# A change to a kernel

A Trainium2 kernel in Tile. Each change is traced through the code before it is run; then its result is given, and at the end why.

## The inputs

From the reference program:

~~~python
D_MODEL = 2048
BATCH = 1
SEQ = 512
DEPTH = 1
HEAD_DIM = 64
ATT_WIDTH = 1024
RWKV_WIDTH = 1024
MIX_WIDTH = ATT_WIDTH + RWKV_WIDTH
N_ATT_HEADS = ATT_WIDTH // HEAD_DIM
N_RWKV_HEADS = RWKV_WIDTH // HEAD_DIM
DIL_PATTERNS = ((128, 1), (512, 4), (2048, 16))
ATT_BLOCK = 128
ROPE_THETA = 10000.0
DECAY_LORA = 64
AAA_LORA = 64
GATE_LORA = 160
NORM_EPS = 1e-5
LNX_EPS = 64e-5
SHIFT_WIDTH = 3 * RWKV_WIDTH + DECAY_LORA + AAA_LORA + GATE_LORA
IN_WIDTH = 4 * ATT_WIDTH + SHIFT_WIDTH + RWKV_WIDTH
kernel_name = 'hymba_rwkv7_dilated_attention_hybrid'
_first_inputs = setup_inputs
_narrow_inputs = setup_inputs
~~~

The reference program's inputs, by name, type and shape:

~~~text
x: float32 [1, 512, 2048]
norm_g: float32 [1, 2048]
w_in: float32 [1, 2048, 8480]
shift_mu: float32 [1, 3360]
w0: float32 [1, 1024]
w2: float32 [1, 64, 1024]
a0: float32 [1, 1024]
a2: float32 [1, 64, 1024]
g2: float32 [1, 160, 1024]
k_k: float32 [1, 1024]
k_a: float32 [1, 1024]
r_k: float32 [1, 16, 64]
lnx_g: float32 [1, 1024]
lnx_b: float32 [1, 1024]
w_out: float32 [1, 2048, 2048]
final_g: float32 [2048]
~~~

## The kernel

This version passes the check below. Parts that the changes do not touch are left out, as marked.

~~~python
import math
from contextlib import ExitStack
import numpy as np
import concourse.bass as bass
import concourse.tile as tile
from concourse import mybir
from concourse.masks import make_identity
from concourse._compat import with_exitstack
F32 = mybir.dt.float32
F32R = mybir.dt.float32r
I32 = mybir.dt.int32
AF = mybir.ActivationFunctionType
ALU = mybir.AluOpType
AX = mybir.AxisListType
PSUM = bass.MemoryType.PSUM
DRAM = bass.MemoryType.DRAM
P = 128
T = 512
D = 2048
KT = D // P
NP = 8
C = 64
NCH = T // C
KAPPA = math.exp(-0.5)
EPS = 1e-5
LNX_EPS = 64e-5
VB = 352
PV = {}
# ... lines 29 to 33 left out
NPV = _o
class Model:
    def __init__(self):
        self.clock, self.ready, self.read = 0.0, {}, {}
    def after(self, outs, ins):
        t = 0.0
        for a in ins:
            t = max(t, self.ready.get(a.name, 0.0))
        for a in outs:
            t = max(t, self.ready.get(a.name, 0.0), self.read.get(a.name, 0.0))
        return t
    def done(self, t, outs, ins, latency):
        for a in ins:
            self.read[a.name] = max(self.read.get(a.name, 0.0), t)
        for a in outs:
            self.ready[a.name] = t + latency
class Engine:
    def __init__(self, model, eng, fixed, rate):
        self.model, self.eng, self.fixed, self.rate, self.busy = model, eng, fixed, rate, 0.0
    def cost(self, op, o, args):
        rate = self.rate
        if op == "reciprocal":
            rate = 0.0062
        elif op == "memset":
            return 0.04 + 0.0009 * math.prod(o.shape[1:])
        elif op in ("tensor_scalar", "tensor_copy") and self.fixed == 0.07:
            rate = 0.0006
        return self.fixed + rate * math.prod((args[0] if op == "tensor_reduce" else o).shape[1:])
    def __getattr__(self, op):
        fn = getattr(self.eng, op)
        def call(o, *args, **kw):
            m = self.model
            ins = [a for a in (*args, *kw.values()) if hasattr(a, "tensor")]
            start = max(self.busy, m.clock, m.after([o], ins))
            self.busy = start + self.cost(op, o, ins)
            m.done(self.busy, [o], ins, 0.12)
            return fn(o, *args, **kw)
        return call
    def when(self):
        return self.busy
class Tensor(Engine):
    def __init__(self, model, eng):
        super().__init__(model, eng, 0.0, 0.0)
        self.start = 0.0
    def __getattr__(self, op):
        fn = getattr(self.eng, op)
        def call(o, lhs, rhs, **kw):
            m = self.model
            rows = o.shape[0]
            load = rows * 0.00084
            passes = 2 if rhs.dtype != F32R and op == "matmul" else 1
            hold = math.prod(rhs.shape[1:]) * (1 if rhs.dtype == F32R else 2) / 2400
            if rows < P and o.offset >= 64 * 512:
                hold, passes = 0.02, 1
            w = max(m.after([], [lhs, rhs]), m.read.get(o.name, 0.0))
            for _ in range(passes):
                self.start = max(m.clock, self.start + load, w)
                m.clock = self.start + hold + 0.003
            m.done(m.clock, [o], [lhs, rhs], 0.2)
            return fn(o, lhs, rhs, **kw)
        return call
class Queue(Engine):
    def __init__(self, model, eng):
        super().__init__(model, eng, 0.47, 0.0)
    def dma_start(self, o, i):
        m = self.model
        self.busy = max(self.busy, m.clock, m.after([], [i]), m.read.get(o.name, 0.0)) + 0.47
        m.done(self.busy, [o], [i], 2.0 + math.prod(o.shape) / 90e3)
        return self.eng.dma_start(o, i)
@with_exitstack
def hymba_kernel(ctx: ExitStack, tc: tile.TileContext, xT, x, wa, wb, wo, pv, w2a2, g2, fg,
                 cst, rope, amask, bmask, out):
    nc = tc.nc
    ctx.enter_context(tc.manual_schedule())
    model = Model()
    V = Engine(model, nc.vector, 0.07, 0.00104)
    S = Engine(model, nc.scalar, 0.06, 0.00095)
    G = Engine(model, nc.gpsimd, 0.15, 0.0020)
    TE = Tensor(model, nc.tensor)
    Q = Queue(model, nc.sync)
    hp = ctx.enter_context(tc.tile_pool(name="hp", bufs=1))
    cp = ctx.enter_context(tc.tile_pool(name="cp", bufs=1))
    wp = ctx.enter_context(tc.tile_pool(name="wp", bufs=3))
    kp = ctx.enter_context(tc.tile_pool(name="kp", bufs=1))
    sp = ctx.enter_context(tc.tile_pool(name="sp", bufs=4))
    pm = ctx.enter_context(tc.tile_pool(name="pm", bufs=4, space=PSUM))
    pp = ctx.enter_context(tc.tile_pool(name="pp", bufs=4, space=PSUM))
    dp = ctx.enter_context(tc.tile_pool(name="dp", bufs=1, space=DRAM))
    K1N, K2N, K4N, RAWN, AHEAD = 6, 20, 9, 2, 2
    def k2(shape, name, dt=F32):
        return kp.tile(shape, dt, tag="k2", bufs=K2N, name=name)
    def k1(shape, name, dt=F32):
        return kp.tile(shape, dt, tag="k1", bufs=K1N, name=name)
    def k4(shape, name, dt=F32):
        return kp.tile(shape, dt, tag="k4", bufs=K4N, name=name)
    def ps(name, shape=(P, 512)):
        return pp.tile(list(shape), F32, tag="ps", name=name)
    def small(shape, name, bufs=12, dt=F32):
        return sp.tile(shape, dt, tag=f"s{shape[1]}", bufs=4 if shape[1] == 4 else bufs, name=name)
    pvt = cp.tile([P, NPV], F32, name="pvt")
    nc.scalar.dma_start(pvt, pv)
    def col(n, i):
        return pvt[:, PV[n] + i:PV[n] + i + 1]
    csts = cp.tile([P, 576], F32, name="csts")
    ident = csts[:, 0:128]
    qmask = csts[:, 128:192]
    fmask = csts[:, 192:320]
    gmask = [csts[:, 320:448], csts[:, 448:576]]
    bmt = cp.tile([P, 2 * P], F32, name="bmt")
    ones = k2([P, P], "ones")
    V.memset(ones, 1.0)
    bonesr = cp.tile([P, P], F32R, name="bonesr")
    hw0 = cp.tile([P, 16], F32, name="hw0")
    omu = cp.tile([P, 27], F32, name="omu")
    V.tensor_scalar(omu, pvt[:, 0:27], -1.0, 1.0, ALU.mult, ALU.add)
    warm = cp.tile([P, 1], F32, name="warm")
    S.activation(warm, ones[:, 0:1], AF.Tanh)
    hth, htl, normed = [], [], []
    rstd = cp.tile([P, T], F32, name="rstd")
    rtok = cp.tile([P, 4], F32, name="rtok")
    xt_b, xq_b, Lb = [], [], []
    def prologue():
        acc = k2([P, T], "acc")
        xs, sqs = [], []
        def load_x(k):
            xs.append(k2([P, T], f"xk{k}"))
            Q.dma_start(xs[k], xT[k])
        def square(k):
            if k == 0:
                sqs.append(xs[0])
                return
            sq = k2([P, T], f"xsq{k}")
            S.activation(sq, xs[k], AF.Square)
            G.tensor_tensor(acc, acc, sq, ALU.add)
        load_x(0)
        feed.load(0, 2)
        feed.load(1, 2)
        load_x(1)
        feed.load(0, 2)
        feed.load(1, 2)
        for k in range(KT):
            if k >= 2:
                load_x(k)
            if k in (6, 7):
                feed.load()
            hh = hp.tile([P, T], F32R, tag=f"hh{k}", name=f"hh{k}")
            hl = hp.tile([P, T], F32R, tag=f"hl{k}", name=f"hl{k}")
            S.activation(hh, xs[k], AF.Copy, scale=col("norm_g", k))
            V.scalar_tensor_tensor(hl, xs[k], col("norm_g", k), hh.bitcast(F32), ALU.mult, ALU.subtract)
            if k == 0:
                G.tensor_tensor(acc, xs[0], xs[0], ALU.mult)
            if k in (0, 2):
                feed.split(k // 2, 2, 0)
                feed.split(k // 2, 2, 1)
            if k >= 1:
                square(k)
            if k in (8, 9):
                feed.split(0)
                feed.split(1)
            hth.append(hh)
            htl.append(hl)
        Q.dma_start(csts, cst[:, 0:576])
        feed.load()
        feed.load()
        start(rms(acc), 0.916, acc)
        for i in range(2):
            xq_b.append(dp.tile([NCH, P, 32], F32, name=f"xq{i}"))
            xt_b.append(cp.tile([P, NCH, C], F32, name=f"xtf{i}"))
            Lb.append(cp.tile([P, NCH, P], F32, name=f"L{i}"))
        start(later(), 23.7)
    def later():
        bones = k2([P, P], "bones")
        Q.dma_start(bones, cst[:, 576:704])
        Q.dma_start(bmt, bmask)
        yield 1.59, bones
        V.tensor_copy(bonesr, bones)
        V.tensor_scalar(hw0, pvt[:, PV["w0"]:PV["w0"] + 16], 0.5, None, ALU.mult)
        for i in range(2):
            G.memset(xt_b[i], 0.0)
            G.tensor_copy(Lb[i][H[i], :, H[i]], ident[H[i], H[i]][:, None, :].to_broadcast([64, NCH, C]))
            yield 0.5, G
    def rms(acc):
        pr = ps("pr")
        for t in range(4):
            TE.matmul(pr[:, t:t + 1], acc[:, t * P:(t + 1) * P], ones[:, 0:1], start=True, stop=True)
        ms = small([P, 4], "ms")
        V.tensor_scalar(ms, pr[:, 0:4], 1.0 / D, EPS, ALU.mult, ALU.add)
        rs = yield from rsqrt(ms, "in")
        V.tensor_copy(rtok, rs)
        dg = k2([P, T], "dg")
        for t in range(4):
            V.tensor_scalar(dg[:, t * P:(t + 1) * P], ident, rtok[:, t:t + 1], None, ALU.mult)
        yield 1.266, dg
        prb = ps("prb")
        TE.matmul(prb, ones, dg, start=True, stop=True)
        V.tensor_copy(rstd, prb)
        normed.append(True)
    chunks = []
    extra = {3}
    class Feeder:
        def __init__(self):
            self.loaded = self.split_done = self.taken = 0
            self.raw, self.hl = {}, {}
        def load(self, i=None, nparts=1):
            part = 0
            if i is None:
                i = self.loaded
                if i >= len(chunks):
                    return
                self.loaded += 1
            elif i in self.raw:
                part = 1
            else:
                self.loaded += 1
            src, shape, name = chunks[i]
            n = shape[1] * shape[2]
            raw = self.raw.get(i) if part else wp.tile([P, 1024], F32, tag="raw", bufs=RAWN, name=f"raw{i}_{name}")
            dst = raw[:, :n].rearrange("p (a b) -> p a b", b=shape[2])
            w = shape[1] // nparts
            sl = slice(part * w, part * w + w)
            Q.dma_start(dst[:, sl, :], src[:, sl, :])
            self.raw[i] = raw
        def split(self, part, nparts=2, i=None):
            i = self.split_done if i is None else i
            if i >= len(chunks) or i not in self.raw:
                return
            src, shape, name = chunks[i]
            n = shape[1] * shape[2]
            if part == 0:
                if i in extra:
                    self.hl[i] = (k4([P, 1024], f"whi{i}", F32R), k4([P, 1024], f"wlo{i}", F32R))
                else:
                    self.hl[i] = (wp.tile([P, 1024], F32R, tag="whi", name=f"whi{i}"),
                                  wp.tile([P, 1024], F32R, tag="wlo", name=f"wlo{i}"))
            hi, lo = self.hl[i]
            sl = slice(part * n // nparts, (part + 1) * n // nparts)
            raw = self.raw[i]
            S.activation(hi[:, sl], raw[:, sl], AF.Copy)
            V.tensor_tensor(lo[:, sl], raw[:, sl], hi[:, sl].bitcast(F32), ALU.subtract)
            if part == nparts - 1:
                self.split_done += 1
                del self.raw[i]
        def get(self):
            i = self.taken
            self.taken += 1
            src, shape, name = chunks[i]
            n = shape[1] * shape[2]
            hi, lo = self.hl.pop(i)
            return (hi[:, :n].rearrange("p (a b) -> p a b", b=shape[2]),
                    lo[:, :n].rearrange("p (a b) -> p a b", b=shape[2]))
        def tick(self, j):
            if self.split_done < self.taken + AHEAD or self.split_done in extra:
                if j in (1, 3):
                    self.split(j // 2)
            if j == 4 and self.loaded < self.split_done + RAWN:
                self.load()
# ... lines 290 to 292 left out
    def wait_for(lat, *on):
        t = model.clock
        for x in on:
            t = max(t, x.when() if isinstance(x, Engine) else model.ready[x.name])
        return t + lat
    mark, credit, last, QUANT = [0.0], [0.0], [0.0], 0.18
    def pump():
        credit[0] = min(CAP, credit[0] + SHARE * (model.clock - mark[0]))
        mark[0] = model.clock
        if model.clock < last[0] + QUANT:
            return
        for s_ in sorted(sides, key=lambda s: (s[2], s[1])):
            while s_[1] <= model.clock and credit[0] > (-DEBT, 0, -99.0)[s_[2]]:
                t = model.clock
                try:
                    wait = next(s_[0])
# ... lines 309 to 311 left out
                finally:
                    credit[0] -= model.clock - t
                s_[1] = wait_for(*(wait if isinstance(wait, tuple) else (wait,)))
        if mark[0] != model.clock:
            last[0] = model.clock
        mark[0] = model.clock
    def first_evac(f, a):
        while not normed:
            yield 0.675
        f(a)
        yield 0.6
    def idle(us):
        model.clock += us
        pump()
    CAP, SHARE, DEBT = 0.8, 1.4, 2.4
    def start(gen, *wait, rank=1):
        sides.append([gen, wait_for(*(wait or (0.0,))), rank])
    def after(n, fn):
        deferred.append([n, fn])
    def step():
        for d_ in list(deferred):
            d_[0] -= 1
            if d_[0] <= 0:
                deferred.remove(d_)
                d_[1]()
        pump()
    items = []
    def add_a(nt, name, fn):
        for kc in range(2):
            chunks.append((wa[nt, :, kc * 8:kc * 8 + 8, :], (P, 8, P), name))
        items.append(("a", name, fn))
    def add_aa(nts, names, fns):
        for kc in range(2):
            for nt, name in zip(nts, names):
                chunks.append((wa[nt, :, kc * 8:kc * 8 + 8, :], (P, 8, P), name))
        items.append(("aa", names, fns))
    def add_v(b, fn):
        for kc in range(8):
            chunks.append((wb[b, :, kc * 2:kc * 2 + 2, :], (P, 2, VB), f"v{b}"))
        items.append(("v", b, fn))
    def add_o(nb, fn):
        for kc in range(8):
            chunks.append((wo[nb, :, kc * 2:kc * 2 + 2, :], (P, 2, 512), f"o{nb}"))
        items.append(("o", nb, fn))
    def add_half(nb, half, fn, last):
        for kc in range(4):
            if last:
                extra.add(len(chunks))
            chunks.append((wo[nb, :, kc * 4:kc * 4 + 4, half * 256:half * 256 + 256], (P, 4, 256), f"o{nb}{half}"))
        items.append(("t" if last else "h", nb, fn))
    def add_call(fn):
        items.append(("c", None, fn))
    def run_main():
        for kind, name, fn in items:
            if kind == "c":
                fn()
            elif kind == "a":
                acc_ps = pm.tile([P, T], F32, tag="mm", name=f"mm_{name}")
                for kc in range(2):
                    hi, lo = feed.get()
                    for kk in range(8):
                        k = kc * 8 + kk
                        TE.matmul(acc_ps, hi[:, kk, :], hth[k], start=(k == 0), stop=False)
                        step()
                        TE.matmul(acc_ps, hi[:, kk, :], htl[k], start=False, stop=False)
                        step()
                        TE.matmul(acc_ps, lo[:, kk, :], hth[k], start=False, stop=(k == KT - 1))
                        feed.tick(kk)
                        step()
                after(2, lambda f=fn, a=acc_ps: f(a))
            elif kind == "aa":
                accs = [pm.tile([P, T], F32, tag="mm", name=f"mm_{nm}") for nm in name]
                for kc in range(2):
                    hl = [feed.get() for _ in name]
                    for kk in range(8):
                        k = kc * 8 + kk
                        for i, (hi, lo) in enumerate(hl):
                            TE.matmul(accs[i], hi[:, kk, :], hth[k], start=(k == 0), stop=False)
                            step()
                            TE.matmul(accs[i], hi[:, kk, :], htl[k], start=False, stop=False)
                            step()
                            TE.matmul(accs[i], lo[:, kk, :], hth[k], start=False, stop=(k == KT - 1))
                            feed.tick((2 * kk + i) % 8)
                            step()
                for f, a in zip(fn, accs):
                    start(first_evac(f, a))
            elif kind == "h":
                accs = [pm.tile([P, 256], F32, tag="mm", name=f"mh{t}") for t in range(4)]
                for kc in range(4):
                    hi, lo = feed.get()
                    for kk in range(4):
                        k = kc * 4 + kk
                        for t in range(4):
                            tsl = slice(t * P, (t + 1) * P)
                            TE.matmul(accs[t], mh[k][:, tsl], hi[:, kk, :], start=(k == 0), stop=False)
                            TE.matmul(accs[t], mh[k][:, tsl], lo[:, kk, :], start=False, stop=False)
                            step()
                            TE.matmul(accs[t], ml[k][:, tsl], hi[:, kk, :], start=False, stop=(k == KT - 1))
                            feed.tick((kk * 4 + t) % 8)
                            step()
                after(2, lambda f=fn, a=accs: f(a))
            elif kind == "t":
                hl = [feed.get() for _ in range(4)]
                for t in range(4):
                    tsl = slice(t * P, (t + 1) * P)
                    a = pp.tile([P, 256], F32, tag="ps", name=f"mt{t}")
                    for k in range(KT):
                        hi, lo = (w[:, k % 4, :] for w in hl[k // 4])
                        TE.matmul(a, mh[k][:, tsl], hi, start=(k == 0), stop=False)
                        TE.matmul(a, mh[k][:, tsl], lo, start=False, stop=False)
                        TE.matmul(a, ml[k][:, tsl], hi, start=False, stop=(k == KT - 1))
                        step()
                    fn(t, a)
            else:
                n = VB if kind == "v" else 512
                while deferred and kind == "v":
                    deferred.pop(0)[1]()
                pool, tag = (pp, "ps") if kind == "o" and name % 2 else (pm, "mm")
                acc_ps = [pool.tile([P, 512], F32, tag=tag, name=f"m{kind}{name}{t}") for t in range(4)]
                hs_, ls_ = (hth, htl) if kind == "v" else (mh, ml)
                for kc in range(8):
                    hi, lo = feed.get()
                    for kk in range(2):
                        k = kc * 2 + kk
                        for t in range(4):
                            o = acc_ps[t][:, 0:n]
                            tsl = slice(t * P, (t + 1) * P)
                            TE.matmul(o, hs_[k][:, tsl], hi[:, kk, :], start=(k == 0), stop=False)
                            step()
                            TE.matmul(o, hs_[k][:, tsl], lo[:, kk, :], start=False, stop=False)
                            step()
                            TE.matmul(o, ls_[k][:, tsl], hi[:, kk, :], start=False, stop=(k == KT - 1))
                            feed.tick(kk * 4 + t)
                            step()
                after(2, lambda f=fn, a=acc_ps: f(a))
    def until(cond):
        while not cond():
            idle(0.2)
    def drain():
        while sides or deferred:
            step()
            idle(1.0)
    def shift_evac(src, mu, name, rows=P, scaled=True):
        u = k2([P, T + 1], f"u_{name}")
        G.memset(u[:rows, 0:1], 0.0)
        if scaled:
            V.tensor_tensor(u[:rows, 1:T + 1], src, rstd[:rows], ALU.mult)
        else:
            S.copy(u[:rows, 1:T + 1], src)
        d = k2([P, T], f"d_{name}")
        S.activation(d[:rows], u[:rows, 1:T + 1], AF.Copy, scale=omu[:rows, mu:mu + 1])
        V.scalar_tensor_tensor(d[:rows], u[:rows, 0:T], pvt[:rows, mu:mu + 1], d[:rows], ALU.mult, ALU.add)
        return d
    def flip_t(o, i, idn, row):
        if row == 0:
            TE.transpose(o, i, idn)
        else:
            TE.matmul(o, i, idn, start=True, stop=True)
    spill = {}
    def spill_out(key, t):
        d = dp.tile([P, T], F32, name=f"sp_{key}")
        Q.dma_start(d, t)
        spill[key] = d
    H = [slice(0, 64), slice(64, 128)]
    def evac(o, i, scale=None):
        if V.busy + 0.1 < S.busy:
            if scale is None:
                V.tensor_copy(o, i)
            else:
                V.tensor_scalar(o, i, scale, None, ALU.mult)
        elif scale is None:
            S.copy(o, i)
        else:
            S.activation(o, i, AF.Copy, scale=scale)
    state = {}
    scanned, solved, merged, built, half = set(), set(), set(), set(), {}
    def c3(t):
        return t.rearrange("p (c t) -> p c t", t=C)
    def hilo(src, name):
        hi = k2([P, T], f"h_{name}", F32R)
        lo = k2([P, T], f"l_{name}", F32R)
        S.activation(hi, src, AF.Copy)
        V.tensor_tensor(lo, src, hi.bitcast(F32), ALU.subtract)
        return hi, lo
    def blocks(dst, src, flip, name):
        z = k2([P, NCH, C], name)
        V.transpose(z.rearrange("p c t -> p (c t)"), src)
        yield 0.1, z
        for h in range(2):
            for i in range(2):
                for j in range(2):
                    if not flip and i == j:
                        continue
                    r = 64 * h + 32 * i
                    ro = 64 * (1 - h if flip else h) + 32 * j
                    evac(dst(h)[ro:ro + 32, :, 32 * i:32 * i + 32], z[r:r + 32, :, 32 * j:32 * j + 32])
                    yield 0.3
    wsp = {}
    def wprep(p):
        pc = slice(p * P, (p + 1) * P)
        wst = k1([P, 2, P], f"wst{p}")
        for h in range(2):
            Q.dma_start(wst[H[h]], w2a2[:, pc].rearrange("(j p) n -> p j n", j=2))
        yield 0.304, wst
        wsh = cp.tile([P, 2, P], F32R, tag="wsh", bufs=1, name=f"wsh{p}")
        wsl = cp.tile([P, 2, P], F32R, tag="wsl", bufs=1, name=f"wsl{p}")
        S.activation(wsh, wst, AF.Copy)
        yield 0.1, wsh
        V.tensor_tensor(wsl, wst, wsh.bitcast(F32), ALU.subtract)
        wsp[p] = (wsh, wsl)
    def pre(p, r, k, v):
        wsh, wsl = wsp.pop(p)
        kk = k2([P, T], f"kk{p}")
        S.activation(kk, k, AF.Copy, scale=col("k_k", p))
        sq = k2([P, T], f"sq{p}")
        S.activation(sq, kk, AF.Square)
        yield 0.0, sq
        zq = k2([P, T], f"zq{p}")
        V.transpose(zq, sq)
        rq, rt = (sp.tile([P, 32], F32, tag=n, bufs=1, name=f"{n}{p}") for n in ("rq", "rt"))
        G.memset(rq[:, 16:32], 0.0)
        V.tensor_reduce(rq[:, 0:16].rearrange("p (b c) -> p c b", b=2), zq.rearrange("p (c b s) -> p c b s", b=2, s=32), AX.X, ALU.add)
        V.transpose(rt, rq)
        yield 0.0, rt
        ssd = dp.tile([2, NCH, 2, 2, 32], F32, name=f"ssd{p}")
        for h in range(2):
            for i in range(2):
                for b in range(2):
                    r0 = 64 * h + 32 * i + 8 * b
                    Q.dma_start(ssd[i, :, h, b], rt[r0:r0 + 8])
        ssb = sp.tile([P, 2, 32], F32, tag="ssb", bufs=2, name=f"ssb{p}")
        for g in range(4):
            Q.dma_start(ssb[32 * g:32 * g + 32], ssd.rearrange("i c h b t -> (c h b) i t"))
        yield 0.0
        pw = ps(f"pw{p}")
        TE.matmul(pw, wsh[:, 0, :], tws[0], start=True, stop=False)
        TE.matmul(pw, wsl[:, 0, :], tws[0], start=False, stop=True)
        sw = k2([P, T], f"sw{p}")
        S.activation(sw, pw, AF.Tanh, bias=hw0[:, p:p + 1], scale=0.5)
        S.activation(sw, sw, AF.Copy, scale=0.5, bias=0.5)
        yield 1.0
        pa = ps(f"pa{p}")
        TE.matmul(pa, wsh[:, 1, :], tws[1], start=True, stop=False)
        TE.matmul(pa, wsl[:, 1, :], tws[1], start=False, stop=True)
        a = k2([P, T], f"a{p}")
        S.activation(a, pa, AF.Tanh, bias=hw0[:, 8 + p:9 + p], scale=0.5)
        S.activation(a, a, AF.Copy, scale=0.5, bias=0.5)
        cum = k2([P, T], f"cum{p}")
        for j in range(2):
            V.tensor_tensor_scan(cum[:, j * 256:j * 256 + 256], bmt, sw[:, j * 256:j * 256 + 256], 0.0, ALU.mult, ALU.add)
        yield 0.2, cum
        W = k2([P, NCH, C + 1], f"W{p}")
        G.memset(W[:, :, 0:1], 1.0)
        S.activation(W[:, :, 1:C + 1], c3(cum), AF.Exp, scale=-KAPPA)
        wi = k2([P, NCH, C], f"wi{p}")
        S.activation(wi, c3(cum), AF.Exp, scale=KAPPA)
        yield 0.1, W
        bt = k2([P, T], f"bt{p}")
# ... lines 570 to 572 left out
        V.tensor_tensor(c3(bt), c3(bt), wi, ALU.mult)
        wc = small([P, NCH], f"wc{p}")
        V.tensor_copy(wc[:, :, None], W[:, :, C:C + 1])
        yield 0.1, bt
# ... lines 577 to 590 left out
        md = dp.tile([NCH, P, 32], F32, name=f"md{p}")
        Q.dma_start(md.rearrange("c p t -> p c t"), mc)
        while p >= 1 and p - 1 not in solved:
            yield 0.5
        Mp = k4([P, 32, 32], f"Mp{p}")
# ... lines 596 to 598 left out
        rn2 = sp.tile([P, 32], F32, tag="rn2", bufs=2, name=f"rn2_{p}")
        V.tensor_tensor(rn2, ssb[:, 0, :], ssb[:, 1, :], ALU.add)
        V.tensor_scalar(rn2, rn2, 1e-24, None, ALU.max)
        V.reciprocal(rn2, rn2)
        start(subst(p, Mp, rn2), 0.06, Mp, rn2, rank=-1)
        V.tensor_scalar(a, a, -1.0, col("k_a", p), ALU.add, ALU.mult)
        V.scalar_tensor_tensor(k, a, 1.0, k, ALU.add, ALU.mult)
        rk = k2([P, T], f"rk{p}")
        V.scalar_tensor_tensor(rk, r, col("r_k", p), k, ALU.mult, ALU.mult)
# ... lines 608 to 616 left out
        spill_out(f"bn{p}", bn)
        while p >= 1 and p - 1 not in built:
            yield 0.5
        L = Lb
        X = [k4([P, NCH, P], f"X{h}_{p}") for h in range(2)]
# ... lines 622 to 626 left out
        FT = k4([P, NCH, P], f"FT{p}")
# ... lines 628 to 643 left out
        yield 0.2
        yield from blocks(lambda h: X[h][:, :, H[h]], bt, True, f"zb{p}")
        A = [k2([P, NCH, C], f"A{h}_{p}") for h in range(2)]
        yield from blocks(lambda h: A[h], v, True, f"zv{p}")
        for h in range(2):
            G.memset(A[h][H[h], 0, :], 0.0)
        state[p] = dict(X=X, L=L, FT=FT, A=A, xt=xt_b[p % 2], wc=wc)
        yield 0.5
    def subst(p, Mp, rn2):
        while p >= 1 and p - 1 not in solved:
            yield 0.287
        V.tensor_tensor(Mp, Mp, rn2[:, None, :].to_broadcast([P, 32, 32]), ALU.mult)
        XT = sp.tile([P, 8, 32], F32, tag="XT", bufs=1, name=f"XT{p}")
        tmp = sp.tile([P, 8, 32], F32, tag="Xtmp", bufs=1, name=f"Xtmp{p}")
# ... lines 658 to 662 left out
        for j in range(31):
            n = 31 - j
            G.tensor_tensor(tmp[:, :, j + 1:32], XT[:, :, j:j + 1].to_broadcast([P, 8, n]),
                            Mp[:, j, j + 1:32][:, None, :].to_broadcast([P, 8, n]), ALU.mult)
            G.tensor_tensor(XT[:, :, j + 1:32], XT[:, :, j + 1:32], tmp[:, :, j + 1:32], ALU.add)
            yield -1.5, G
        solved.add(p)
        xq = xq_b[p % 2]
        for g in range(4):
            Q.dma_start(xq.rearrange("c (q g s) t -> g (c q) s t", q=4, g=4)[g], XT[32 * g:32 * g + 32])
        start(merges(p), rank=0)
        start(build(p), rank=0)
        start(scan(p), rank=0)
    def merges(p):
        while p >= 2 and p - 2 not in scanned:
            yield 2.16
        mo, xt, xqv = half.pop(p), xt_b[p % 2], xq_b[p % 2].rearrange("c p t -> p c t")
# ... lines 680 to 683 left out
        yield 0.531, xd
        def merge(lhs, xs, tag, blocks):
            xn = k1([P, NCH, 32], f"xn{tag}{p}")
            V.transpose(xn.rearrange("p c t -> p (c t)"), xs.rearrange("p c t -> p (c t)"))
            yield 0.1, xn
            zp = ps(f"zp{tag}{p}", (P, 2, NCH, 32))
# ... lines 690 to 707 left out
        while p not in state or p not in merged:
            yield 0.5
        st = state[p]
        X, L, FT, xt = (st[n] for n in ("X", "L", "FT", "xt"))
# ... lines 712 to 727 left out
    def scan(p):
        while p not in built or (p >= 1 and p - 1 not in scanned):
# ... lines 730 to 733 left out
        for c in range(NCH):
            if c % 4 == 0:
                Y = ps(f"Y{p}{c}", (P, 2, 4, C))
# ... lines 737 to 772 left out
    def rsqrt(vv, name):
        n = vv.shape[1]
        t = small([P, n], f"rt_{name}")
        y = small([P, n], f"ry_{name}")
        V.tensor_scalar(t.bitcast(I32), vv.bitcast(I32), 1, None, ALU.logical_shift_right)
        V.tensor_scalar(y.bitcast(I32), t.bitcast(I32), -1.0, float(0x5F3759DF), ALU.mult, ALU.add)
        for _ in range(3):
            V.scalar_tensor_tensor(t, y, -0.5, y, ALU.mult, ALU.mult)
            V.tensor_tensor(t, t, vv, ALU.mult)
            V.scalar_tensor_tensor(y, t, 1.5, y, ALU.add, ALU.mult)
            yield 0.0, y
        return y
    rp, am = [], []
    def att_consts():
        for i in range(2):
            c_ = Lb[0].rearrange("p c t -> p (c t)")[:, i * T:(i + 1) * T]
            Q.dma_start(c_, rope[i])
            G.tensor_tensor(c_, c_, rstd, ALU.mult)
            rp.append(c_)
        for i, (o_, n_) in enumerate(((0, 384), (384, 384), (768, 512))):
            m_ = (Lb[1].rearrange("p c t -> p (c t)")[:, 0:T], Lb[1].rearrange("p c t -> p (c t)")[:, T:2 * T], xt_b[0].rearrange("p c t -> p (c t)"))[i]
            Q.dma_start(m_[:, 0:n_], amask[:, o_:o_ + n_])
            am.append(m_)
    def att_mask(t):
        return (am[0][:, 0:128], am[0][:, 128:384], am[1][:, 0:384], am[2])[t]
    vt = []
    glt = {}
    def v_alloc():
        for t in range(4):
            vt.append(k4([P, 1024], f"vt{t}"))
    def v_evac(b, acc_ps):
        n = VB if b < 2 else VB - 32
        for t in range(4):
# ... lines 806 to 815 left out
    def sig(dst, src):
        S.activation(dst, src, AF.Tanh, scale=0.5)
        V.tensor_scalar(dst, dst, 0.5, 0.5, ALU.mult, ALU.add)
# ... lines 819 to 848 left out
    def assemble(g, j, rot):
# ... lines 850 to 861 left out
        for pr_ in range(2):
# ... lines 863 to 871 left out
            else:
                for h in range(2):
                    raw_ = raws[2 * pr_ + h]
                    kd = k2([P, T], f"kd_{g}{pr_}{h}", F32R)
                    klo = k2([P, T], f"kl_{g}{pr_}{h}", F32R)
                    S.activation(kd, raw_, AF.Copy)
                    V.tensor_tensor(klo, raw_, kd.bitcast(F32), ALU.subtract)
                    tl_["k", h] = kd
# ... lines 880 to 883 left out
    def two(pa, t):
        o = 256 if t == 3 else 0
        return pa[:, o:o + 768].rearrange("p (j c) -> p j c", j=2)[:, :, t * P - o:t * P - o + P]
    def att(g):
        units = [(2 * g + pr_, t) for pr_ in range(2) for t in range(4)]
        po, ssb_, pts = {}, {}, {}
        for u in range(len(units) + 2):
            if u < len(units):
# ... lines 892 to 896 left out
                for h in range(2):
# ... lines 898 to 900 left out
                    ss = k2([P, T], f"ss{pair}{h}{t}")
                    nm = small([P, 1], f"nm{pair}{h}{t}")
                    V.tensor_tensor_reduce(ss[:, 0:nv], sc[:, 0:nv], att_mask(t), -0.125, 3.0e38,
                                           ALU.add, ALU.min, accum_out=nm)
                    den = small([P, 1], f"den{pair}{h}{t}")
                    S.activation(ss[:, 0:nv], ss[:, 0:nv], AF.Exp, bias=nm, scale=-1.0, accum_out=den)
                    ssb_[u, h] = (ss, den)
            if u >= 2:
                pair, t = units[u - 2]
                if t == 3:
                    po[pair] = pm.tile([P, T], F32, tag="mm", name=f"po{pair}")
# ... lines 912 to 918 left out
                if t == 3:
                    if f"s{pair}" in spill:
                        o = yl.pop(pair)
                        V.tensor_tensor(o, o, po.pop(pair), ALU.mult)
                    else:
                        o = k2([P, T], f"o{pair}")
                        S.copy(o, po.pop(pair))
                    spill_out(f"o{pair}", o)
                elif t == 2 and f"s{pair}" in spill:
                    fetch_y(pair, f"s{pair}")
            if 1 <= u <= len(units):
                pair, t = units[u - 1]
                for h in range(2):
# ... lines 932 to 938 left out
                    if t == 0:
                        S.copy(pa[:, 0:P], pt[:, 0:P])
                    else:
                        S.copy(two(pa, t),
                               pt[:, 0:2 * P].rearrange("p (j c) -> p j c", j=2))
# ... lines 944 to 953 left out
    def gl128_evac(p_):
        d = shift_evac(p_, PV["mu_gl"], "gl128")
        sig(d, d)
        glt[0] = cp.tile([P, T], F32R, tag="ph", bufs=2, name="g128h")
        glt[1] = cp.tile([P, T], F32R, tag="ph", bufs=2, name="g128l")
        S.activation(glt[0], d, AF.Copy)
        V.tensor_tensor(glt[1], d, glt[0].bitcast(F32), ALU.subtract)
    mix = [None] * 16
    gated = set()
    yl = {}
    def fetch_y(idx, key):
        y = k2([P, T], f"yl{idx}")
        Q.dma_start(y, spill[key])
        yl[idx] = y
    def gate_g(p):
# ... lines 969 to 973 left out
        gh = cp.tile([P, 2, P], F32R, tag="wsh", bufs=1, name=f"gh{p}")
        gl = cp.tile([P, 2, P], F32R, tag="wsl", bufs=1, name=f"gl{p}")
        fetch_y(8 + p, f"y{p}")
        yield 1.56, gw, yl[8 + p]
        S.activation(gh, gw, AF.Copy)
        V.tensor_tensor(gl[:, 0, :], gw[:, 0, :], gh[:, 0, :].bitcast(F32), ALU.subtract)
        S.activation(gl[0:64, 1, :], gw[0:64, 1, :], AF.Copy)
        V.tensor_tensor(gl[64:128, 1, :], gw[64:128, 1, :], gh[64:128, 1, :].bitcast(F32), ALU.subtract)
        yield 1.611, gl
# ... lines 983 to 987 left out
        V.tensor_tensor(yl[8 + p], yl[8 + p], pg, ALU.mult)
        gated.add(8 + p)
        yield 0.0
    def gate(idx, z_ps):
        until(lambda: idx < 8 or idx in gated)
        y = yl.pop(idx, None)
        z = k2([P, T], f"zz{idx}")
        V.tensor_tensor(z, z_ps, rstd, ALU.mult)
        th = k2([P, T], f"zt{idx}")
        S.activation(th, z, AF.Tanh, scale=0.5)
        V.scalar_tensor_tensor(th, th, 1.0, z, ALU.add, ALU.mult)
        if y is None:
            V.tensor_scalar(th, th, 0.5, None, ALU.mult)
# ... lines 1001 to 1004 left out
    KO = list(range(8, 16)) + list(range(8))
    mh, ml = [], []
    def mix_split():
        for i, f in enumerate(KO):
            while mix[f] is None:
                yield 4.614
            h_ = hp.tile([P, T], F32R, tag=f"hh{i}", name=f"mh{f}")
            l_ = hp.tile([P, T], F32R, tag=f"hl{i}", name=f"ml{f}")
            S.activation(h_, mix[f], AF.Copy)
            V.tensor_tensor(l_, mix[f], h_.bitcast(F32), ALU.subtract)
            mh.append(h_)
            ml.append(l_)
            yield 1.05
    fgt = []
    ssq = cp.tile([P, 4, 5], F32, name="ssq")
    yt = {}
    def residual(nb):
        for t in range(4):
            yt[t, nb] = k2([P, 512], f"y{nb}{t}")
            Q.dma_start(yt[t, nb], x[t * P:(t + 1) * P, nb * 512:(nb + 1) * 512])
    def out_add(t, nb, sl, i, a):
        y = yt[t, nb][:, sl]
        V.tensor_tensor(y, y, a, ALU.add)
        S.activation(a, y, AF.Square, accum_out=ssq[:, t, i:i + 1])
        if i < 4:
            G.tensor_tensor(y, y, fgt[nb][:, sl], ALU.mult)
    def out_evac(nb, accs):
        for t in range(4):
            out_add(t, nb, slice(0, 512), nb, accs[t])
    def half_evac(accs):
        for t in range(4):
            out_add(t, 3, slice(0, 256), 3, accs[t])
    def last_evac(t, a):
        out_add(t, 3, slice(256, 512), 4, a)
        rs_ = small([P, 1], f"rs{t}")
        V.tensor_reduce(rs_, ssq[:, t, :], AX.X, ALU.add)
        V.tensor_scalar(rs_, rs_, 1.0 / D, EPS, ALU.mult, ALU.add)
        S.activation(rs_, rs_, AF.Sqrt)
        V.reciprocal(rs_, rs_)
        row = out[t * P:(t + 1) * P]
        for nb in (0, 2, 1):
            y = yt[t, nb]
            if nb == 2:
                S.activation(y, y, AF.Copy, scale=rs_)
            else:
                V.tensor_scalar(y, y, rs_, None, ALU.mult)
            Q.dma_start(row[:, nb * 512:(nb + 1) * 512], y)
        y = yt[t, 3]
        S.activation(y[:, 0:256], y[:, 0:256], AF.Copy, scale=rs_)
        V.scalar_tensor_tensor(y[:, 256:512], y[:, 256:512], rs_, fgt[3][:, 256:512], ALU.mult, ALU.mult)
        Q.dma_start(row[:, 1536:2048], y)
    rkv = {}
    tlh = {}
    tws = []
    def lora_evac(p_):
        t_ = shift_evac(p_, PV["mu"] + 24, "lora")
        S.activation(t_[0:64], t_[0:64], AF.Tanh)
        start(lora_stack(t_), 0.0, t_)
    def stack(dst, src, los):
        S.activation(dst, src, AF.Copy)
        for r in los:
            V.tensor_tensor(dst[r], src[r], dst[r].bitcast(F32), ALU.subtract)
    def lora_stack(t_):
        dup = [k2([P, T], f"dup{j}") for j in range(2)]
        for j in range(2):
            for h in range(2):
                Q.dma_start(dup[j][H[h]], t_[H[j]])
        yield 0.06, dup[0], dup[1]
        for j in range(2):
            tw = cp.tile([P, T], F32R, tag="ph", bufs=2, name=f"tws{j}")
            stack(tw, dup[j], (H[1],))
            tws.append(tw)
    def rkv_evac(p, which, mi, p_):
        rkv[p, which] = shift_evac(p_, PV["mu"] + mi, f"{which}{p}")
        if which == "v":
            r, k, v = (rkv.pop((p, n)) for n in "rkv")
            start(pre(p, r, k, v), 0.0, v)
    add_aa((0, 9), ("lora", "k0"), (lora_evac, lambda a: rkv_evac(0, "k", 8, a)))
    NZ, EARLY = 7, {2: 1, 3: 1, 4: 1, 5: 1, 6: 1}
    zs = iter(range(NZ))
    def add_z(n):
        for _ in range(n):
            p = next(zs, None)
            if p is not None:
                add_a(42 + p, f"z{p}", lambda a, p=p: gate(p, a))
    for p in range(NP):
        add_z(EARLY.get(p, 0))
        add_call(lambda p=p: until(lambda: p < 3 or p - 3 in scanned))
        if p:
            add_a(1 + 8 + p, f"k{p}", lambda a, p=p: rkv_evac(p, "k", 8 + p, a))
        add_a(1 + p, f"r{p}", lambda a, p=p: rkv_evac(p, "r", p, a))
        add_call(lambda p=p: start(wprep(p)))
        add_a(1 + 16 + p, f"v{p}", lambda a, p=p: rkv_evac(p, "v", 16 + p, a))
    add_z(NZ)
    add_a(41, "gl128", gl128_evac)
    add_call(lambda: until(lambda: NP - 1 in half))
    add_call(v_alloc)
    for b in range(3):
        add_v(b, lambda a, b=b: v_evac(b, a))
        if b == 0:
            add_call(lambda: until(lambda: 6 in scanned))
    add_call(lambda: until(lambda: NP - 1 in built))
    add_call(att_consts)
    for g in range(4):
        for i in range(4):
            add_a(25 + 4 * g + i, f"qk{g}{i}", lambda a, g=g, i=i: rope_evac(g, i, a))
    for p in range(NP):
        add_call(lambda p=p: start(gate_g(p), 0.21))
        add_a(50 + p, f"z{8 + p}", lambda a, p=p: gate(8 + p, a))
    for p in range(NZ, NP):
        add_call(lambda p=p: fetch_y(p, f"o{p}"))
        if p == NP - 1:
            add_call(lambda: pre_mix())
        add_a(42 + p, f"z{p}", lambda a, p=p: gate(p, a))
    def pre_mix():
        drain()
        for p in range(NZ):
            fetch_y(p, f"o{p}")
            mix[p] = yl.pop(p)
        start(mix_split(), 4.875)
    def pre_out():
        drain()
        for nb in range(4):
            f_ = k2([P, 512], f"fg{nb}")
            Q.dma_start(f_, fg[nb * 512:(nb + 1) * 512][None, :].to_broadcast([P, 512]))
            fgt.append(f_)
        residual(0)
    add_call(pre_out)
    for nb in range(3):
        add_o(nb, lambda a, nb=nb: out_evac(nb, a))
        add_call(lambda nb=nb: residual(nb + 1))
    add_half(3, 0, half_evac, False)
    add_half(3, 1, last_evac, True)
# ... lines 1138 to 1140 left out
def _consts():
# ... lines 1142 to 1156 left out
    rope = np.stack([np.tile(np.cos(ang).T, (4, 1)), np.tile(np.sin(ang).T, (4, 1))]).astype(np.float32)
# ... lines 1158 to 1169 left out
def _layout(inp):
    f = {k: np.asarray(v) for k, v in inp.items()}
    A = 1024
# ... lines 1173 to 1193 left out
    cols = np.concatenate(cols)
    wa = w[:, cols].reshape(KT, P, nt, P).transpose(2, 1, 0, 3)
    vcols = np.concatenate([2 * A + np.arange(A), lo0 + 256 + np.arange(32)])
    wb = w[:, vcols].reshape(KT, P, 3, VB).transpose(2, 1, 0, 3)
    wo = f["w_out"][0].reshape(KT, P, 4, 512)
    wo = wo[list(range(8, 16)) + list(range(8))].transpose(2, 1, 0, 3)
    mu = f["shift_mu"][0]
    pv = np.zeros((P, NPV), np.float32)
    def put(n, i, v):
        pv[:len(v), PV[n] + i] = v
# ... lines 1204 to 1222 left out
def kernel(**inputs):
# ... lines 1224 to 1228 left out
    for name, a in arrs.items():
        arrays[f"in_{name}_dram"] = a
        args.append(nc.dram_tensor(f"in_{name}_dram", a.shape, mybir.dt.from_np(a.dtype), kind="ExternalInput").ap())
    args.append(nc.dram_tensor("out_0_dram", (T, D), F32, kind="ExternalOutput").ap())
# ... lines 1233 to 1237 left out
~~~

## The check

Each version is built for the chip and then run in the instruction-level simulator with its race detector on. The run must end, and the outputs must be finite and agree with the reference within bounds. A version can fail by a data race, a semaphore race, a deadlock, NaN or inf, wrong values, a read of memory that it has not written, or a refusal by the build. The simulator fills memory that was never written with NaN and refuses most reads of bytes that still belong to an earlier tile. Tile gives a tile its slot at its first write; tiles of one tag take their slots in the order in which the code first writes them, while other ready work may be reordered; a deadlock over slots is found when the kernel is built. The race detector takes semaphore waits and drains, with what follows from them, as order. Queue order serves between TensorE's matmuls and transposes, except in the row-tile case below; on another engine it does not order a compute instruction's write after an earlier compute instruction's read, whatever the distance. It also counts as data races, when nothing orders them, two engines on one PSUM bank and 32-partition quadrant, reads included; two matmuls from different row tiles of one tiling mode into one bank and quadrant; and two Pool instructions in which different Q7 cores both read or both write the same 16 partitions, the cores being counted from each operand's start partition. A wait on an engine's compute instruction covers its earlier compute instructions. Most reads of SBUF or PSUM bytes last written under another tensor's name are refused, padding included.

## Change 1, to the kernel above

~~~diff
--- before.py
+++ after.py
@@ -111,6 +111,7 @@
     G = Engine(model, nc.gpsimd, 0.15, 0.0020)
     TE = Tensor(model, nc.tensor)
     Q = Queue(model, nc.sync)
+    SQ = Queue(model, nc.scalar)
     hp = ctx.enter_context(tc.tile_pool(name="hp", bufs=1))
     cp = ctx.enter_context(tc.tile_pool(name="cp", bufs=1))
     wp = ctx.enter_context(tc.tile_pool(name="wp", bufs=3))
@@ -154,17 +155,21 @@
     xt_b, xq_b, Lb = [], [], []
     def prologue():
         acc = k2([P, T], "acc")
-        xs, sqs = [], []
+        xs = []
         def load_x(k):
             xs.append(k2([P, T], f"xk{k}"))
             Q.dma_start(xs[k], xT[k])
-        def square(k):
-            if k == 0:
-                sqs.append(xs[0])
-                return
-            sq = k2([P, T], f"xsq{k}")
-            S.activation(sq, xs[k], AF.Square)
-            G.tensor_tensor(acc, acc, sq, ALU.add)
+        def squares():
+            for k in range(KT):
+                S.activation(xs[k], xs[k], AF.Square)
+                if k == 1:
+                    V.tensor_tensor(acc, xs[0], xs[1], ALU.add)
+                elif k:
+                    V.tensor_tensor(acc, acc, xs[k], ALU.add)
+                if k % 2:
+                    yield 0.0, S
+            yield 0.0, acc
+            yield from rms(acc)
         load_x(0)
         feed.load(0, 2)
         feed.load(1, 2)
@@ -180,13 +185,9 @@
             hl = hp.tile([P, T], F32R, tag=f"hl{k}", name=f"hl{k}")
             S.activation(hh, xs[k], AF.Copy, scale=col("norm_g", k))
             V.scalar_tensor_tensor(hl, xs[k], col("norm_g", k), hh.bitcast(F32), ALU.mult, ALU.subtract)
-            if k == 0:
-                G.tensor_tensor(acc, xs[0], xs[0], ALU.mult)
             if k in (0, 2):
                 feed.split(k // 2, 2, 0)
                 feed.split(k // 2, 2, 1)
-            if k >= 1:
-                square(k)
             if k in (8, 9):
                 feed.split(0)
                 feed.split(1)
@@ -195,7 +196,7 @@
         Q.dma_start(csts, cst[:, 0:576])
         feed.load()
         feed.load()
-        start(rms(acc), 0.916, acc)
+        start(squares(), 0.0, rank=-1)
         for i in range(2):
             xq_b.append(dp.tile([NCH, P, 32], F32, name=f"xq{i}"))
             xt_b.append(cp.tile([P, NCH, C], F32, name=f"xtf{i}"))
@@ -378,7 +379,10 @@
                         TE.matmul(acc_ps, lo[:, kk, :], hth[k], start=False, stop=(k == KT - 1))
                         feed.tick(kk)
                         step()
-                after(2, lambda f=fn, a=acc_ps: f(a))
+                if normed:
+                    after(2, lambda f=fn, a=acc_ps: f(a))
+                else:
+                    start(first_evac(fn, acc_ps))
             elif kind == "aa":
                 accs = [pm.tile([P, T], F32, tag="mm", name=f"mm_{nm}") for nm in name]
                 for kc in range(2):
@@ -520,6 +524,8 @@
         V.tensor_tensor(wsl, wst, wsh.bitcast(F32), ALU.subtract)
         wsp[p] = (wsh, wsl)
     def pre(p, r, k, v):
+        while p not in wsp:
+            yield 0.3
         wsh, wsl = wsp.pop(p)
         kk = k2([P, T], f"kk{p}")
         S.activation(kk, k, AF.Copy, scale=col("k_k", p))
@@ -1035,24 +1041,26 @@
         for t in range(4):
             out_add(t, 3, slice(0, 256), 3, accs[t])
     def last_evac(t, a):
+        pre_ = small([P, 1], f"sum{t}")
+        V.tensor_reduce(pre_, ssq[:, t, 0:4], AX.X, ALU.add)
+        V.tensor_scalar(pre_, pre_, 1.0 / D, EPS, ALU.mult, ALU.add)
         out_add(t, 3, slice(256, 512), 4, a)
         rs_ = small([P, 1], f"rs{t}")
-        V.tensor_reduce(rs_, ssq[:, t, :], AX.X, ALU.add)
-        V.tensor_scalar(rs_, rs_, 1.0 / D, EPS, ALU.mult, ALU.add)
-        S.activation(rs_, rs_, AF.Sqrt)
+        S.activation(rs_, ssq[:, t, 4:5], AF.Sqrt, bias=pre_, scale=1.0 / D)
         V.reciprocal(rs_, rs_)
         row = out[t * P:(t + 1) * P]
+        two_ = SQ if t == 3 else Q
+        y = yt[t, 3]
+        V.scalar_tensor_tensor(y[:, 256:512], y[:, 256:512], rs_, fgt[3][:, 256:512], ALU.mult, ALU.mult)
+        S.activation(y[:, 0:256], y[:, 0:256], AF.Copy, scale=rs_)
+        two_.dma_start(row[:, 1536:2048], y)
         for nb in (0, 2, 1):
             y = yt[t, nb]
             if nb == 2:
                 S.activation(y, y, AF.Copy, scale=rs_)
             else:
                 V.tensor_scalar(y, y, rs_, None, ALU.mult)
-            Q.dma_start(row[:, nb * 512:(nb + 1) * 512], y)
-        y = yt[t, 3]
-        S.activation(y[:, 0:256], y[:, 0:256], AF.Copy, scale=rs_)
-        V.scalar_tensor_tensor(y[:, 256:512], y[:, 256:512], rs_, fgt[3][:, 256:512], ALU.mult, ALU.mult)
-        Q.dma_start(row[:, 1536:2048], y)
+            (two_ if nb == 2 else Q).dma_start(row[:, nb * 512:(nb + 1) * 512], y)
     rkv = {}
     tlh = {}
     tws = []
~~~

### Trace

1. The hunks in order.
- `SQ = Queue(model, nc.scalar)`: a second DMA issuer, on the ACT queue.
- `prologue`: `square` becomes the generator `squares`. It squares `xs[k]` in place on ScalarE, sums into `acc` on VectorE, then runs `rms(acc)`. Tag `k2` (`K2N` = 20), tiles [128, 512] fp32; the `xsq` tiles are gone.
- The Pool write `acc = xs[0]*xs[0]` and the `square(k)` calls leave the k loop.
- `start(rms(acc), ...)` becomes `start(squares(), 0.0, rank=-1)`.
- Kind "a": evacuation goes through `first_evac` while `normed` is empty; PSUM tag `mm`, 4 slots.
- `pre`: a Python wait for `wsp[p]`.
- `last_evac`: new `pre_` (tag `s1`, 12 slots), Sqrt with a pointer bias, stores reordered, some on `SQ`.

2. Is `acc` written before it is read? At k=0 only `xs[0]` is squared. At k=1 `V.tensor_tensor(acc, xs[0], xs[1], ALU.add)` writes all of `acc`. At k=2, 8 and 15 `elif k:` adds `xs[k]`. All 16 squares enter once. `hh` and `hl` read `xs[k]` in the prologue loop, which is traced before `squares` starts. The in-place square is therefore a write after a ScalarE read and a VectorE read of the same tile, and Tile tracks both. The sum equals the old one.

3. Which waits go with the removed Pool block? Those on `acc` and `xsq`, and Pool's wait on the load of `xs[0]`. `rms` reads `acc` by `TE.matmul(pr[:, t:t + 1], acc[...], ones[:, 0:1], ...)`, now after the k=15 add on VectorE, a tracked read after write.

4. Do the `k2` slots suffice in the prologue? `ones` is first written by `V.memset(ones, 1.0)` and lives until `TE.matmul(prb, ones, dg, ...)`. `xs[0..15]` now all live until `squares`. `acc` takes its slot at k=1 of `squares`. That is 1 + 16 + 1 = 18 of 20. `bones` in `later` may add one: 19. Each `xs[k]` frees after its add, and `dg` is written after all of them. Every other `k2` writer of this period sits in `shift_evac`, held by `first_evac` until `normed`. The count never exceeds 20.

5. When does `squares` run? `pump` sorts by `(s[2], s[1])`, so rank -1 comes first. Its threshold `(-DEBT, 0, -99.0)[-1]` is -99.0, so credit never blocks it. It advances whenever `model.clock` passes the `S` time it yielded. By the model, each Square costs 0.06 + 0.00095·512 ≈ 0.55 and each add ≈ 0.60. Sixteen trips, plus the splits on the same engines, come to roughly 10 to 20, and `rms` adds under 10. The "aa" item has 96 matmuls; the `lo` load and the f32r `hold` 512/2400 ≈ 0.21 give about 21 in all. `r0` and `v0` each add about 10. So `normed` is set near the end of "aa" or during `r0`.

6. Can PSUM tag `mm` run out? First writes in order: `mm_lora`, `mm_k0`, `mm_r0`, `mm_v0` fill the 4 slots. The fifth, `mm_k1`, needs one of these four, such as `mm_lora`, read by `shift_evac`. If that read were traced after the first matmul of `mm_k1`, it still depends on `rstd`, among others. `rstd` depends on the `pr` and `prb` matmuls, which would have to sit behind `mm_k1` on TensorE for a cycle through `rstd`. `mm_k1` begins near clock 42 by step 5, after `normed`. With that estimate the cycle does not form, though the margin rests on the model's figures.

7. Can `v0` be evacuated before `k0` or `r0` is in `rkv`? `rkv_evac` pops all three at "v". When all are deferred they share rank 1 and retry every 0.675. The order within one `pump` follows `s[1]`, which need not be the start order. The danger needs `normed` to be still empty, or set only just before, when `v0` finishes, near clock 42. Step 5 puts it earlier. Then `v0` takes `after(2, ...)`, and `r0`, started about 10 earlier, has had many retries. Rank 1 needs `credit[0] > 0`; credit grows by `SHARE` times the clock advance and drops only when a side advances the clock. The lines of `pump` that handle an ended generator are left out.

8. `pre`: `while p not in wsp: yield 0.3` only delays the pop until `wprep` has stored `wsp[p]`. No operand changes.

9. `rstd` is read in `shift_evac` only after `normed.append(True)`, which follows `V.tensor_copy(rstd, prb)`. The new branch in kind "a" keeps `r0` from reading it unwritten. `ident` in `rms` comes from `Q.dma_start(csts, ...)`, traced before `start(squares(), ...)`.

10. `last_evac`: who writes `ssq[:, t, 0:4]` before the new reduce? `out_evac` writes columns 0 to 2 for nb = 0, 1, 2, and `half_evac` writes column 3. `half_evac` is deferred by `after(2, ...)` at the end of "h". In "t", `step()` runs once per k, so it fires at k=1 of t=0, for all four t. `fn(0, a)` comes after k=15. Column 4 is written by `out_add(t, 3, slice(256, 512), 4, a)` through `accum_out`, before the Sqrt. Every column read has a prior writer.

11. The Sqrt directly follows that accumulator write on ScalarE. The Trainium skill, page "VectorE: DVE Perf Modes", warns that a same-engine read after write, a ScalarE accumulator output included, needs a semaphore. `accum_out=ssq[:, t, i:i + 1]` is an operand of the traced instruction and Tile emits the wait from the access history of `ssq`. `pre_` is written on VectorE and read as bias on ScalarE, a cross-engine dependency on one tile.

12. Value: the Trainium skill, page "ScalarE: Activation LUTs", gives func(scale·in + bias). Here that is sqrt(ssq4/2048 + (ssq0..3)/2048 + 1e-5), the old quantity. A [128, 1] fp32 SBUF bias with an immediate scale is a legal form.

13. Tag `s1`: `pre_` and `rs_` are both [128, 1], two per t, 8 tiles in 12 slots, and both die within their own t.

14. Output scaling. For nb=3, columns 0:256 got `fgt` in `half_evac` (i=3 < 4) and now get `rs_`. Columns 256:512 (i=4) get both in the `scalar_tensor_tensor`. The store `row[:, 1536:2048]` follows both writes of `y`. nb = 0, 2, 1 are unchanged, and the four column ranges are disjoint.

15. `SQ` stores for t=3. The Trainium skill, page "DMA: Bandwidth & Descriptors", lists ACT as a hardware-descriptor issuer for plain copies. The copy is fp32 SBUF to fp32 DRAM with no cast. Its neighbour on ACT is the Copy that writes `y`; the DMA reads that tile, so Tile places a completion wait. The two queues write disjoint bytes of `out`.

16. No certain fault was found. The possible ones both hang on the timing of `normed`: a failed `rkv.pop` at build (step 7), then a slot deadlock on `mm` or `k2` (steps 4, 6). The riskiest new access is the in-place `S.activation(xs[k], xs[k], AF.Square)` on tiles held 18 to 19 deep in 20 slots. It is closed by `while not normed:` in `first_evac`, which holds back the other `k2` writers. The forecast is that the version passes.

Verdict before the run: it passes the check (chance of passing: 80 in 100).

### Result

The version passed the check. It also gave the right result on a Trainium2 chip.

## Why change 1 passed

A near version read memory that it had not written, or went out of bounds:

~~~text
RuntimeError: Attempt to read data for sbuf tensor rstd_92 (id: 14) accessed memory that's uninitialized
~~~

From that version to this one:

~~~diff
--- before.py
+++ after.py
@@ -380,5 +380,8 @@
                         feed.tick(kk)
                         step()
-                after(2, lambda f=fn, a=acc_ps: f(a))
+                if normed:
+                    after(2, lambda f=fn, a=acc_ps: f(a))
+                else:
+                    start(first_evac(fn, acc_ps))
             elif kind == "aa":
                 accs = [pm.tile([P, T], F32, tag="mm", name=f"mm_{nm}") for nm in name]
~~~

The weak place is the evacuation of an item of kind "a". The change moves `rms` behind the 16 trips of `squares`, so `V.tensor_copy(rstd, prb)` is traced later than before. The rule comes from the code: every evacuation through `shift_evac` with `scaled=True`, its default, reads `rstd` in `V.tensor_tensor(u[:rows, 1:T + 1], src, rstd[:rows], ALU.mult)`, and a read traced before the first write has no writer to wait on.

In the old kernel only the "aa" item went through `first_evac`. The "a" items were protected by timing alone, since `start(rms(acc), 0.916, acc)` let `rms` begin 0.916 after `acc` was ready by the model.

The near version kept the bare `after(2, lambda f=fn, a=acc_ps: f(a))`. It fires at the second `step()` after the item has ended and does not test `normed`. Its message names an uninitialized read of `rstd_92`. It does not name the reader, which is likely the `shift_evac` of `r0`, the first "a" item.

This version tests `if normed:` and otherwise calls `start(first_evac(fn, acc_ps))`. There `while not normed:` holds `f(a)` until `normed.append(True)`, which follows the write of `rstd`. The near run shows that `normed` was still empty when at least one "a" item ended, so the `else` branch is needed.

The trace in hindsight. Step 9 decided it: the new branch keeps an "a" evacuation from reading `rstd` unwritten. One conclusion is shown false, that of step 5, on which the order of events rested. Step 5 put `normed` "near the end of "aa" or during `r0`"; the near run puts it after the end of an "a" item, likely `r0`, so the estimate was early. Steps 6 and 7 rested on that estimate, step 7 also on left-out lines of `pump`. The pass settles both doubts for this schedule: no deadlock on `mm`, no failed `rkv.pop`, with less margin than assumed. The count of 19 in 20 `k2` slots recounts correctly. Step 16 ranked the in-place Square as riskiest; the fault that a run shows was the `rstd` read.

To carry over. When a change delays the generator that first writes a shared tile such as `rstd`, list every deferred callback that reads the tile and check that each is gated on the flag set after the write, not on a step count that used to be long enough.
